# A change to a kernel

A Trainium2 kernel in raw Bass. Each change is traced through the code before it is run; then its result is given, and at the end why.

## The inputs

From the reference program:

~~~python
D_MODEL = 1024
BATCH = 1
SEQ = 512
DEPTH = 1
DEC_BATCH = 8
DEC_SEQ = 4
PAST_LEN = 2048
PAGE_SIZE = 128
N_META = 16
MLA_HEADS = 8
QK_NOPE = 64
QK_ROPE = 32
V_DIM = 64
Q_RANK = 256
KV_RANK = 128
ROPE_THETA = 10000.0
Q_BLOCK = 128
SM_SCALE = (QK_NOPE + QK_ROPE) ** -0.5
ML_HEADS = 4
ML_DH = 128
ML_W = ML_HEADS * ML_DH
CHUNK = 64
MLA_W = MLA_HEADS * V_DIM
MIX_W = MLA_W + ML_W
O_CQ = 0
O_CKV = O_CQ + Q_RANK
O_KR = O_CKV + KV_RANK
O_MQ = O_KR + QK_ROPE
O_MK = O_MQ + ML_W
O_MV = O_MK + ML_W
O_MO = O_MV + ML_W
O_G = O_MO + ML_W
IN_W = O_G + 2 * ML_HEADS
PEER_HEADS = 8
N_KEYS = 128
N_EXPERTS = N_KEYS * N_KEYS
PEER_DQ = 256
PEER_TOPK = 16
PEER_BLOCK = 256
DN_ALPHA = (2.0 * DEPTH) ** 0.25
DN_BETA = (8.0 * DEPTH) ** -0.25
EPS = 1e-5
kernel_name = "hymba_mla_mlstm_peer_step"
~~~

The reference program's inputs, by name, type and shape:

~~~text
x_prompt: float32 [1, 512, 1024]
x_sample: float32 [8, 4, 1024]
cache_ckv: float32 [1, 160, 128, 128]
cache_kpe: float32 [1, 160, 128, 32]
page_table: int32 [8, 16]
state_C: float32 [1, 8, 4, 128, 128]
state_n: float32 [1, 8, 4, 128]
state_m: float32 [1, 8, 4]
meta_tokens: float32 [16, 1024]
ln_in_g: float32 [1024]
ln_in_b: float32 [1024]
w_in: float32 [1, 1024, 2472]
b_gates: float32 [1, 8]
q_norm_g: float32 [1, 256]
w_qb: float32 [1, 256, 768]
kv_norm_g: float32 [1, 128]
w_kvb: float32 [1, 128, 1024]
mh_norm_g: float32 [1, 512]
w_o: float32 [1, 1024, 1024]
ln1_g: float32 [1, 1024]
ln1_b: float32 [1, 1024]
w_pq: float32 [1, 1024, 2048]
sub_keys: float32 [1, 8, 2, 128, 128]
expert_u: float32 [1, 16384, 1024]
expert_v: float32 [1, 16384, 1024]
ln2_g: float32 [1, 1024]
ln2_b: float32 [1, 1024]
~~~

## The kernel

This version passes the check below. Parts that the changes do not touch are left out, as marked.

~~~python
from contextlib import ExitStack
import concourse.bass as bass
from concourse import mybir
ALU = mybir.AluOpType
ACT = mybir.ActivationFunctionType
F32 = mybir.dt.float32
F32R = mybir.dt.float32r
I32 = mybir.dt.int32
U32 = mybir.dt.uint32
AX = mybir.AxisListType.X
D = 1024
KD = D // 128
NS = 32
SB, SS = 8, 4
NPR = 528
NT = NS + NPR
TR = 112
TI = NT // TR
ST = TI - 1
S0 = ST * TR
GW = (S0, TR)
# ... lines 22 to 27 left out
NH, NOPE, ROPE, VD = 8, 64, 32, 64
MH, DH = 4, 128
QR, KVR = 256, 128
SM_SCALE = float((NOPE + ROPE) ** -0.5)
PAGES, PAGE = 16, 128
PH, NK, TOPK = 8, 128, 16
# ... lines 34 to 40 left out
Z0W = QR + KVR + ROPE + 2 * MH
CONSTS = dict(ident=128, iota=128, ones=128, mask=TI * NT, ltd0=TR, ltdc=TR, lt01=TR, ltz=TR, smask=SB * NS, sellast=128,
              lsel=NS, selb=SB, lastb=SB, pmask=1, cos=TI * 16, sin=TI * 16)
VECS = dict(qg=QR, kvg=KVR, mhg=MH * DH, bg=2 * MH, m0=TI * MH)
def offsets(table, at=0):
# ... lines 46 to 50 left out
CO, C_END = offsets(CONSTS)
VO, V_END = offsets(VECS, C_END)
SMALL = V_END
NB = 2
RING = 6
SLOW = 4
LATE = 16
HALF = TD // 2
NHALF = 2 * ND
EARLY = NHALF - 1
XT0 = 5608
H0 = XT0 + KD * NT
TOP = 53000
def build(nc, x, consts, vecs, lnin, ln1, ln2, w_in, w_qb, w_uk, w_uv, w_o, w_pq, sub_keys,
          eu, ev, euv, cache, pages, ct0, nt0,
          o_y, o_ckv, o_kpe, o_c, o_n, o_m, o_cs, o_ns):
    with ExitStack() as ctx:
        ps = ctx.enter_context(nc.psum_tensor("ps", [128, 8, 512], F32))
        ptab = ctx.enter_context(nc.sbuf_tensor("ptab", [1, SB * PAGES], I32))
        def sem(name):
# ... lines 71 to 76 stand in the diff
        whole.close()
        def view(off, *dims, rows=128, r0=0):
            n = 1
            for d in dims:
                n *= d
            a = lo[r0:r0 + rows, off:off + n] if off < H0 else hi[r0:r0 + rows, off - H0:off - H0 + n]
            if len(dims) == 1:
                return a
            if len(dims) == 2:
                return a.rearrange("p (a b) -> p a b", a=dims[0])
            if len(dims) == 3:
                return a.rearrange("p (a b c) -> p a b c", a=dims[0], b=dims[1])
            return a.rearrange("p (a b c d) -> p a b c d", a=dims[0], b=dims[1], c=dims[2])
        def const(name, *dims, rows=128):
            off, n = (CO | VO)[name]
            return view(off, *(dims or (n,)), rows=rows)
        ident, iota, ones = const("ident"), const("iota"), const("ones")
# ... lines 94 to 110 left out
        gat = small(TI, 2 * MH)
        gabs, glog = small(TI, MH), small(TI, MH)
        lf, cum, cs = small(TI, MH), small(TI, MH), small(TI, MH)
# ... lines 114 to 120 left out
        ssq = small(TI, 2)
# ... lines 122 to 126 left out
        hT = view(XT0, KD, NT)
        cs_bc = view(XT0, MH, NT)
        wexp = view(XT0 + MH * NT, MH, NT, rows=TR)
        hid = view(H0, TI, D, rows=TR)
# ... lines 131 to 133 left out
        tt = view(TT0, 8, NT)
        MQ0 = TT0 + 8 * NT
        mqT = view(MQ0, MH, NT)
        Z0 = MQ0 + MH * NT
        z0 = view(Z0, TI, Z0W, rows=TR)
        ZK = Z0 + TI * Z0W
# ... lines 140 to 152 stand in the diff
        QRK = QRT + 2 * NT
        qrk = view(QRK, TI, NH * ROPE, rows=TR)
        QL = QRK + TI * NH * ROPE
        qlT = view(QL, NH, NT)
# ... lines 157 to 159 left out
        WUK = 51876
        wuk, wuv = view(WUK, 4, 128), view(WUK + 512, NH * VD)
# ... lines 162 to 174 left out
        dg = view(XT0 + MH * NT, 2, MH, TR, rows=TR)
# ... lines 176 to 285 left out
        def rounded(name, at, *dims):
            if at > placed[0]:
                ctx.enter_context(nc.sbuf_tensor(f"before_{name}", [128, at - placed[0]], F32))
# ... lines 289 to 292 left out
            return ctx.enter_context(nc.sbuf_tensor(name, [128, *dims], F32R))
# ... lines 294 to 304 left out
        hl = [rounded("hl0", 52388, ND * TD)[:, :], hl1]
        assert SPARE + D + 2 * ND * TD <= STG and 52388 + ND * TD <= TOP
# ... lines 307 to 313 stand in the diff
            "mla_s mla_max mla_exp mla_p mla_tps mla_pt mla_o mla_done "
            "inter_ps numt_done numi_ps inter_done ml_m ml_w ml_qk ml_p ml_tps ml_pt ml_num ml_h hvar hstd ml_gated "
# ... lines 316 to 318 left out
            "keep_done wo_in ln1_in row_out xm_ps xm_done wo_ps res_done pq_in0 pq_in1 pq_ps pq_done sc_ps sc_done l1_done "
            "tk_lin tk_exp tk_pick tr_ps tr_done oh_done gm_ps ev_done gs0 gs1 "
# ... lines 321 to 334 stand in the diff
            return slice(G0[n], G0[n] + GW[n])
        def bc(ap, axis, n):
            return ap.unsqueeze(axis).broadcast_to(ap.shape[:axis] + [n] + ap.shape[axis:]) if isinstance(ap.shape, list) \
                else ap.unsqueeze(axis).broadcast_to(list(ap.shape[:axis]) + [n] + list(ap.shape[axis:]))
        block = ctx.enter_context(nc.Block())
        @block.sync
        def _(sp):
            sp.dma_start(hid[:, 0, :], x[0:TR, :]).then_inc(s["x0_in"], 16)
# ... lines 343 to 366 stand in the diff
                with sp.Fori(0, HP // 4) as kq:
                    for r in range(4):
                        page = sp.value_load(ptab[0:1, bass.ds(kq * 4 + (b * PAGES + r), 1)], min_val=0, max_val=cache.shape[0] - 1)
                        sp.dma_start(even[b % 2][:, bass.ds(kq * 4 + r, 1), :].rearrange("p a c -> p (a c)"),
                                     cache[bass.ds(page, 1)].rearrange("a k c -> (a k) c")).then_inc(c_in[b % 2], 16)
# ... lines 372 to 377 stand in the diff
            sp.wait_ge(s["out_tok"], 32)
            sp.dma_start(wo, w_o).then_inc(s["wo_in"], 16)
# ... lines 380 to 390 left out
            sp.wait_ge(s["pt_in"], 16)
# ... lines 392 to 395 left out
            for i in range(ST):
                sp.wait_ge(s["ln_done"], TI + i + 1)
                sp.dma_start(hrow[tile(i), :], hid[:, i, :]).then_inc(s["row_out"], 16)
            for b in range(2, SB):
                if b in (3, 5):
                    sp.wait_ge(s["pq_ps"], 4 * (b - 1) // 2)
# ... lines 402 to 408 stand in the diff
            for n in range(2):
                sp.dma_start(ln1b[n], ln1[0:TR, n, :]).then_inc(s["ln1_in"], 16)
            sp.wait_ge(s["l1_done"], 1)
            sp.dma_start(wob[0], w_o[:, :, 512:1024]).then_inc(pq_in[0], 16)
# ... lines 413 to 416 left out
            def load_u(blk, p):
                sp.dma_start(uraw[p], eu[blk].rearrange("p k e -> p (k e)")).then_inc(u_in[p], 16)
            table = gates.rearrange("(d e) (b t) -> e d b t", d=NHALF, t=HALF)
            def load_gates(pair, p):
                src = table[:, :, bass.ds(pair * 2, 2), :]
                sp.dma_start(gt[p], src.rearrange("e d b t -> e d (b t)")).then_inc(g_in[p], 16)
# ... lines 423 to 440 left out
            for p in range(2):
                src = table[:, 0:EARLY, p * 2:p * 2 + 2, :]
# ... lines 443 to 473 left out
            sp.dma_start(yt, hrow[DS:S0, :].rearrange("(n p) d -> p n d", p=TD)).then_inc(s["ln2_in"], 16)
            with sp.Fori(12, NK // 4) as j:
                four(j)
            sp.wait_ge(s["ln_done"], 2 * TI + 1)
            sp.dma_start(o_y[AT:DS, :], gsum[0:FT, :]).then_inc(s["out_y"], 16)
            sp.wait_ge(s["ln_done"], 2 * TI + 2)
            sp.dma_start(o_y[S0:NT, :], hidb[0:TR, :]).then_inc(s["out_y"], 16)
            sp.dma_start(o_y[AT - MORE:AT, :], hidb[TR:128, :]).then_inc(s["out_y"], 16)
            for n in range(ND):
                sp.wait_ge(s["ln_done"], 2 * TI + 3 + n)
# ... lines 484 to 486 left out
        def _(pe):
            pe.wait_ge(s["ident_in"], 16)
            def hidden_transposes(n):
                i = n % TI
                pe.wait_ge(s["ln_done"], n + 1)
                if n >= 2:
                    pe.wait_ge(s["ht_done"], n - 1)
                for k in range(KD):
                    last = nc.tensor.transpose(ps[:, 4 + 2 * (n % 2) + k // 4, (k % 4) * TR:(k % 4 + 1) * TR],
# ... lines 496 to 525 stand in the diff
                srcs = [z0[:, i, QR:QR + KVR], kp4[:, i].rearrange("p a r -> p (a r)"), z0[:, i, 0:128], z0[:, i, 128:256]]
                for n, src in enumerate(srcs):
                    nc.tensor.transpose(ps[:, a, n * TR:(n + 1) * TR], src, ident[0:TR, 0:TR])
                for h in range(MH):
# ... lines 530 to 555 stand in the diff
                    pe.wait_ge(s["qrt_done"], i - 1)
                for n in range(2):
                    last = nc.tensor.transpose(ps[:, 4 + i % 2, n * TR:(n + 1) * TR], qrk[:, i, n * 128:(n + 1) * 128],
# ... lines 559 to 565 left out
            pe.wait_ge(s["consts_in"], 32)
            pe.wait_ge(s["lf_ready"], 1)
            for t in range(TI):
                for u in range(t + 1):
                    m = const("ltd0" if t == ST else "ltdc", rows=TR) if u == t else \
                        const("ltz", rows=TR) if t == ST else \
# ... lines 572 to 596 stand in the diff
                last.then_inc(s["mla_s"], 1)
            def turn(src, i):
# ... lines 599 to 602 left out
            def mla_turn(j):
# ... lines 604 to 606 left out
                turn(sbuf_s[j % 3], j // NH).then_inc(s["mla_tps"], 1)
            def mla_values(j):
# ... lines 609 to 612 left out
                for t in range(i + 1):
                    last = nc.tensor.matmul(ps[:, 6 + j % 2, 0:TR], z0[:, t, QR:QR + KVR], sbuf_pt[:, j % 2, tile(t)],
                                            start=(t == 0), stop=(t == i))
                last.then_inc(s["mla_o"], 1)
# ... lines 617 to 628 stand in the diff
                                     mqT[:, h, S0 + 4 * b:S0 + 4 * b + 4], start=True, stop=True)
            for h in range(MH):
                last = nc.tensor.matmul(ps[0:NS, 6, 256 + h * SB:256 + (h + 1) * SB], mqT[:, h, S0:S0 + NS], nst[:, h, :],
# ... lines 632 to 638 left out
            def ml_scores(n):
# ... lines 640 to 642 left out
                nk = TR * (i + 1)
# ... lines 644 to 728 left out
            def keys(b):
# ... lines 730 to 732 left out
                bank, q = 2, pqT[:, b % 2, :]
# ... lines 734 to 852 left out
            for g in range(ND * TD // 4):
# ... lines 854 to 858 left out
                n, at = g // 2 % 2, 4 * (g % 2)
# ... lines 860 to 901 left out
        def _(act):
            steps = [0]
            def step(ins):
                steps[0] += 1
                ins.then_inc(s["act_step"], 1)
                act.wait_ge(s["act_step"], steps[0])
            def copy(out, in_):
                return nc.scalar.activation(out, in_, ACT.Copy)
# ... lines 910 to 915 left out
            def root(i, n, rows=TR):
                act.wait_ge(s["var_ready"], n + 1)
                nc.scalar.activation(rstd[0:rows, i:i + 1], rs1[0:rows], ACT.Sqrt).then_inc(s["std_ready"], 1)
            def hidden_copies(n):
                i = n % TI
                act.wait_ge(s["ht_ps"], n + 1)
                for a in range(2):
                    last = copy(hTb[:, 4 * a:4 * a + 4, 0:TR] if n == TI + ST else hT[:, 4 * a:4 * a + 4, tile(i)],
# ... lines 924 to 969 stand in the diff
                last = copy(sbuf_pt[:, par, 0:n], ps[0:TR, 4, 0:n])
                if i == 4:
                    last = copy(sbuf_pt[:, par, n:n + TR], ps[0:TR, 5, 0:TR])
                return last
            def mla_pt(j):
# ... lines 975 to 977 left out
                pt_copy(j // NH, j % 2).then_inc(s["mla_pt"], 1)
            for j in range(NJ + 2):
                if j < NJ:
                    act.wait_ge(s["mla_max"], j + 1)
                    nk = TR * (j // NH + 1)
                    nc.scalar.activation(sbuf_s[j % 3][:, 0:nk], sbuf_s[j % 3][:, 0:nk], ACT.Exp, bias=nb[:, j % 3],
# ... lines 984 to 989 stand in the diff
                    act.wait_ge(s["ml_num"], n - 1)
                pt_copy(n // MH, n % 2).then_inc(s["ml_pt"], 1)
            for i in range(TI):
                nk = TR * (i + 1)
                act.wait_ge(s["ml_m"], i + 1)
                for h in range(MH):
                    nc.scalar.activation(wexp[:, h, 0:nk], wexp[:, h, 0:nk], ACT.Exp, bias=nm[:, i, h:h + 1]).then_inc(s["ml_w"], 1)
                nc.scalar.activation(emm[:, i, :], mabs[:, i, :], ACT.Exp, scale=-1.0)
                nc.scalar.activation(am[:, i, :], am[:, i, :], ACT.Exp).then_inc(s["ml_w"], 1)
# ... lines 999 to 1001 left out
                nc.scalar.activation(rs4, rs4, ACT.Sqrt).then_inc(s["hstd"], 1)
            act.wait_ge(s["ws_lin"], 1)
            nc.scalar.activation(wsp, wsp, ACT.Exp).then_inc(s["ws_exp"], 1)
            act.wait_ge(s["sws_lin"], 1)
            nc.scalar.activation(wss, wss, ACT.Exp).then_inc(s["sws_exp"], 1)
# ... lines 1007 to 1080 left out
            def gates_copy(g):
# ... lines 1082 to 1085 left out
                at = 4 * (g % (HALF // 4))
# ... lines 1087 to 1154 left out
        def _(pool):
# ... lines 1156 to 1169 left out
            for n in range(first + SLOTS):
# ... lines 1171 to 1180 left out
                at = idxg[:, n:n + 1] if n < first else idxs[:, n - first:n - first + 1]
# ... lines 1182 to 1184 left out
        def _(dve):
            steps = [0]
            v = nc.vector
            def step(ins):
                steps[0] += 1
                ins.then_inc(s["dve_step"], 1)
                dve.wait_ge(s["dve_step"], steps[0])
# ... lines 1192 to 1200 left out
                v.scalar_tensor_tensor(row, row, rstd[0:r, i:i + 1], b[0:r], ALU.mult, ALU.add).then_inc(s["ln_done"], 1)
            dve.wait_ge(s["x0_in"], 16)
            dve.wait_ge(s["ln_in"], 16)
            for i in range(TI):
                if i == 1:
                    dve.wait_ge(s["x_in"], 16)
                layer_norm(hid[:, i, :], i, i, lnv[:, 0, :], lnv[:, 1, :])
            dve.wait_ge(s["consts_in"], 32)
            dve.wait_ge(s["z_done"], TI)
# ... lines 1210 to 1214 left out
            v.tensor_scalar(ssq[:, :, 1], ssq[:, :, 1], 1.0 / QR, 1e-6, ALU.mult, ALU.add).then_inc(s["ssq_ready"], 1)
# ... lines 1216 to 1225 left out
            dve.wait_ge(s["rms_std"], 1)
            step(v.reciprocal(ssq, ssq))
            for i in range(TI):
                ckv, cq = z0[:, i, QR:QR + KVR], z0[:, i, 0:QR]
# ... lines 1230 to 1237 stand in the diff
                ci, si = bc(cos[:, i, :], 1, NH), bc(sin[:, i, :], 1, NH)
                v.tensor_tensor(rqt[:, 0], a, ci, ALU.mult)
# ... lines 1240 to 1250 left out
            dve.wait_ge(s["q_done"], 29)
# ... lines 1252 to 1255 left out
            for n in range(4):
                o = 32 * n
# ... lines 1258 to 1273 stand in the diff
                    .then_inc(s["dg_ready"], 1)
            def mla_max(j):
                nk = TR * (j // NH + 1)
# ... lines 1277 to 1283 stand in the diff
            def mla_norm(j):
                nk = TR * (j // NH + 1)
                dve.wait_ge(s["mla_exp"], j + 1)
                step(v.reciprocal(rrec[:, j % 3], rsum[:, j % 3]))
                v.tensor_scalar(sbuf_s[j % 3][:, 0:nk], sbuf_s[j % 3][:, 0:nk], rrec[:, j % 3], None, ALU.mult)\
                    .then_inc(s["mla_p"], 1)
            def mla_copy(j):
# ... lines 1291 to 1298 stand in the diff
                if 1 <= j <= NJ:
# ... lines 1300 to 1305 stand in the diff
                                 bc(const("selb", rows=NS), 1, MH), ALU.mult))
            step(v.tensor_reduce(nqs, nq, AX, ALU.add))
            dve.wait_ge(s["numi_ps"], 1)
            v.tensor_copy(numi, ps[0:NS, 7, :].rearrange("p (h v) -> p h v", h=MH)).then_inc(s["inter_done"], 1)
            dve.wait_ge(s["csbc_done"], TI)
            v.tensor_copy(tts, tt[:, 0:2, S0:S0 + NS])
            v.tensor_copy(zs, z0[0:NS, ST, QR:QR + KVR]).then_inc(s["keep_done"], 1)
            m0 = const("m0", TI, MH, rows=TR)
            for i in range(TI):
                nk = TR * (i + 1)
# ... lines 1316 to 1324 left out
                v.tensor_tensor(am[:, i, :], m0[:, i, :], mm[:, i, :], ALU.subtract).then_inc(s["ml_m"], 1)
                for h in range(MH):
# ... lines 1327 to 1329 left out
                    src = ps[0:TR, 2 * (n % 2):2 * (n % 2) + 2, :].rearrange("p a b -> p (a b)")[:, 0:nk]
# ... lines 1331 to 1347 left out
                v.tensor_tensor(hbuf, num, bc(rden, 2, DH), ALU.mult).then_inc(s["ml_h"], 1)
# ... lines 1349 to 1358 left out
                for h in range(MH):
                    ins = v.tensor_scalar(hbuf[:, h, :], hbuf[:, h, :], mvh[:, h, 0:1], rs4[:, h:h + 1],
                                          ALU.subtract, ALU.mult)
# ... lines 1362 to 1367 stand in the diff
            step(v.tensor_copy(nml, ps[:, 7, 0:MH]))
            v.tensor_tensor(wsp, cs, bc(nml[0:TR, :], 1, TI), ALU.subtract).then_inc(s["ws_lin"], 1)
            v.tensor_tensor(wss, cs[0:NS, ST, :], mlast, ALU.subtract).then_inc(s["sws_lin"], 1)
            dve.wait_ge(s["ml_pt"], TI * MH)
            v.tensor_tensor(sR, bc(am[0:NS, ST, :], 2, SB), bc(const("lastb", rows=NS), 1, MH), ALU.mult).then_inc(s["sel_ready"], 1)
            dve.wait_ge(s["ws_exp"], 1)
            v.tensor_scalar(wsp[:, ST, :], wsp[:, ST, :], const("pmask", rows=TR), None, ALU.mult).then_inc(s["wsp_done"], 1)
# ... lines 1375 to 1386 left out
            v.tensor_tensor(wsb, bc(wss, 2, SB), bc(const("selb", rows=NS), 1, MH), ALU.mult).then_inc(s["wsb_done"], 1)
# ... lines 1388 to 1410 left out
            def residual(i, g, norm):
                for n in range(2):
                    dve.wait_ge(s["wo_ps"], 2 * i + n + 1)
                    seg = hid[:, i, n * 512:(n + 1) * 512]
                    v.scalar_tensor_tensor(seg, seg, ALPHA, ps[0:TR, (2 * i + n) % 4 if i < ST else 4 + n, :], ALU.mult, ALU.add)\
                        .then_inc(s["res_done"], 1)
# ... lines 1417 to 1422 stand in the diff
                for vals, idx, src, scratch in quads:
                    ins = v.max(vals[:, 0:8], src)
# ... lines 1425 to 1519 left out
            def dense_keys(n):
                at = 2 * TOPK * n
# ... lines 1522 to 1543 left out
            def sm_shift(b):
# ... lines 1545 to 1550 left out
                v.tensor_tensor(p[:, 0:PAGES, :], ps[:, 3, :].rearrange("p (g q) -> p g q", q=NS), bc(m, 1, PAGES),
                                ALU.subtract).then_inc(s["sm_sub"], 1)
            def sm_out(b):
# ... lines 1554 to 1558 left out
                v.tensor_tensor(olB[:, :, 4 * b:4 * b + 4], ps[:, 6, 0:NS].rearrange("p (h t) -> p h t", h=NH),
                                ssum.rearrange("p (h t) -> p h t", h=NH), ALU.mult).then_inc(s["sm_done"], 1)
            for b in range(SB + 1):
# ... lines 1562 to 1573 left out
                    sm_shift(b)
# ... lines 1575 to 1581 stand in the diff
                if b in (3, 5, 7):
# ... lines 1583 to 1596 left out
            def low_part(p, n):
                dve.wait_ge(s["uh_done"], n)
                v.tensor_tensor(ul[p], uraw[p], as32(uh[p]), ALU.subtract).then_inc(s["ul_done"], 1)
            def low_value(p, n, n_free):
# ... lines 1601 to 1603 left out
                v.tensor_tensor(vl[p], vb[p], as32(vh[p]), ALU.subtract).then_inc(s["vl_done"], 1)
# ... lines 1605 to 1610 left out
            for q in range(ND * TD // 8):
# ... lines 1612 to 1628 left out
                at = slice(t % HALF, t % HALF + 8)
# ... lines 1630 to 1684 left out
            def pair_sums(j, p, early, off, gates_of):
                at = j * SLOW + 2 * p if early else j * RING + (2 * p - (RING - SLOW) * LATE)
# ... lines 1687 to 1773 left out
def kernel(**inputs):
# ... lines 1775 to 1788 left out
    vecs = np.concatenate([rows(a[n])[:, 0] for n in ("q_norm_g", "kv_norm_g", "mh_norm_g", "b_gates")] + [m0], axis=1)
# ... lines 1790 to 1794 left out
    w_in = np.stack([tiles(c) for c in order])
# ... lines 1796 to 1807 left out
    ins = dict(
# ... lines 1809 to 1812 left out
        pages=a["page_table"].reshape(1, -1).astype(np.int32),
# ... lines 1814 to 1821 left out
        args.append(nc.dram_tensor(name, v.shape, mybir.dt.from_np(v.dtype), kind="ExternalInput").ap())
    for name, shape in outs.items():
        args.append(nc.dram_tensor(name, shape, F32, kind="ExternalOutput").ap())
# ... lines 1825 to 1835 left out
~~~

## The check

Each version is built for the chip and then run in the instruction-level simulator with its race detector on. The run must end, and the outputs must be finite and agree with the reference within bounds. A version can fail by a data race, a semaphore race, a deadlock, NaN or inf, wrong values, a read of memory that it has not written, or a refusal by the build. The simulator fills memory that was never written with NaN and refuses most reads of bytes that still belong to an earlier tile.

## Change 1, to the kernel above

~~~diff
--- before.py
+++ after.py
@@ -71,6 +71,7 @@
             return ctx.enter_context(nc.semaphore(name))
         gates = nc.dram_tensor("gates", [NHALF * NK, NK * HALF], F32, kind="Internal").ap()
         hrow = nc.dram_tensor("hrow", [S0, D], F32, kind="Internal").ap()
+        hkeep = nc.dram_tensor("hkeep", [NT, D], F32, kind="Internal").ap()
         whole = ExitStack()
         lo = whole.enter_context(nc.sbuf_tensor("lo", [128, H0], F32))
         hi = whole.enter_context(nc.sbuf_tensor("hi", [128, TOP - H0], F32))
@@ -140,13 +141,12 @@
         zkvo = view(ZK, 3, TI, 512, rows=TR)
         zk, zv, zo = zkvo[:, 0], zkvo[:, 1], zkvo[:, 2]
         W0 = ZK + 3 * TI * 512
-        wring = view(W0, 2, KD, 512)
+        wring = [view(at, KD, 512) for at in (W0, W0 + KD * 512, H0)]
         olA, olB = view(W0, NH, S0), view(51492, NH, TR)
-        WQB = 38256
-        wqb = view(WQB, 2, NH * (NOPE + ROPE))
+        wqb = view(ZK + 2 * TI * 512, 2, NH * (NOPE + ROPE))
         Q0 = W0 + 2 * KD * 512
         qnT = view(Q0, 4, NT)
-        sbuf_s = [view(at, NT, rows=TR) for at in (Q0, Q0 + NT, WQB)]
+        sbuf_s = [view(at, NT, rows=TR) for at in (Q0, Q0 + NT, H0 + KD * 512)]
         sbuf_pt = view(Q0 + 2 * NT, 2, NT, rows=TR)
         QRT = Q0 + 4 * NT
         qrT = view(QRT, 2, NT)
@@ -307,7 +307,7 @@
         def as32(ap):
             return ap.bitcast(F32)
         s = {n: sem(n) for n in (
-            "x0_in x_in ident_in consts_in ln_in w_in0 w_in1 uk_in ct_in dve_step act_step "
+            "x0_in x_in ident_in consts_in ln_in w_in0 w_in1 w_in2 uk_in ct_in dve_step act_step "
             "var_ready std_ready ln_done ht_ps ht_done z_ps z_done ssq_ready rms_std "
             "tok_done tt_ps tt_done q_ps q_done rot_done qrt_ps qrt_done qrc_ready qrs_ps qs_ready "
             "ls_abs ls_log lf_ready cum_ps dg_ready dg_ps csbc_done "
@@ -321,14 +321,23 @@
             "u_in0 u_in1 v_in0 v_in1 vh_done vl_done hh_done hl_done g_in0 g_in1 r_in0 r_in1 r_in2 r_in3 r_in4 r_in5 "
             "s_ps a_done h_done y_ps uh_done ul_done xh_done xl_done dot_done gg_done hk_done acc_done ln2_in hg_in gsum_done pt_in "
             "out_tok out_c out_cs out_y").split()}
-        w_in_sem, pq_in, u_in, g_in = ([a, b] for a, b in (
-            (s["w_in0"], s["w_in1"]), (s["pq_in0"], s["pq_in1"]), (s["u_in0"], s["u_in1"]), (s["g_in0"], s["g_in1"])))
+        pq_in, u_in, g_in = ([a, b] for a, b in (
+            (s["pq_in0"], s["pq_in1"]), (s["u_in0"], s["u_in1"]), (s["g_in0"], s["g_in1"])))
         gs = [s["gs0"], s["gs1"]]
         v_in = [s[f"v_in{n}"] for n in range(NB)]
         r_in = [s[f"r_in{n}"] for n in range(RING)]
         c_in, d_in = [s[f"c_in{n}"] for n in range(2)], [s[f"d_in{n}"] for n in range(2)]
         NJ = TI * NH
+        NZ = 4 * TI + 2 * MH
+        ZM, ZV, ZO = 2 * TI, 2 * TI + 2 * MH, 3 * TI + 2 * MH
+        FILL, SPREAD = 2, 21
         PICKS = (0, 8, 56)
+        def spans(p, nk):
+            cut = 512 - 64 * p
+            out = [(0, min(nk, cut), p, 64 * p)]
+            return out + [(cut, nk, p + 1, 0)] if nk > cut else out
+        def scores_at(p, nk):
+            return ps[0:TR, 0:3, :].rearrange("p a b -> p (a b)")[:, 576 * p:576 * p + nk]
         def tile(i):
             return slice(i * TR, (i + 1) * TR)
         def group(n):
@@ -343,24 +352,32 @@
             sp.dma_start(lnv, lnin[0:TR]).then_inc(s["ln_in"], 16)
             sp.dma_start(ident, consts[:, 0:128]).then_inc(s["ident_in"], 16)
             sp.dma_start(hid[:, 1:TI, :], x[TR:NT, :].rearrange("(i p) d -> p i d", p=TR)).then_inc(s["x_in"], 16)
-            for c in range(5):
-                if c >= 2:
-                    sp.wait_ge(s["z_ps"], TI * (c - 1))
-                sp.dma_start(wring[:, c % 2], w_in[c]).then_inc(w_in_sem[c % 2], 16)
-                if c == 0:
-                    sp.dma_start(lo[:, 128:C_END], consts[:, 128:C_END]).then_inc(s["consts_in"], 16)
-                    sp.dma_start(lo[:, C_END:V_END], vecs).then_inc(s["consts_in"], 16)
-                    sp.dma_start(ptab[:, :], pages).then_inc(s["pt_in"], 16)
+            sp.dma_start(wring[0], w_in[0]).then_inc(s["w_in0"], 16)
+            sp.dma_start(lo[:, 128:C_END], consts[:, 128:C_END]).then_inc(s["consts_in"], 16)
+            sp.dma_start(lo[:, C_END:V_END], vecs).then_inc(s["consts_in"], 16)
+            sp.dma_start(ptab[:, :], pages).then_inc(s["pt_in"], 16)
+            sp.dma_start(wring[1], w_in[1]).then_inc(s["w_in1"], 16)
             sp.dma_start(wuk, w_uk).then_inc(s["uk_in"], 16)
             sp.dma_start(wuv, w_uv).then_inc(s["uk_in"], 16)
-            sp.wait_ge(s["z_ps"], 4 * TI)
             sp.dma_start(wqb, w_qb).then_inc(s["uk_in"], 16)
+            for i in range(TI):
+                sp.wait_ge(s["ln_done"], i + 1)
+                sp.dma_start(hkeep[tile(i), :], hid[:, i, :]).then_inc(s["row_out"], 16)
+            sp.wait_ge(s["z_ps"], TI)
+            sp.dma_start(wring[0], w_in[4]).then_inc(s["w_in0"], 16)
+            sp.wait_ge(s["row_out"], 16 * TI)
+            sp.wait_ge(s["ht_ps"], TI)
+            sp.dma_start(wring[2], w_in[3]).then_inc(s["w_in2"], 16)
+            sp.wait_ge(s["z_ps"], 2 * TI)
+            sp.dma_start(wring[1], w_in[2]).then_inc(s["w_in1"], 16)
             sp.wait_ge(s["tok_done"], 1)
             sp.dma_start(o_ckv.rearrange("(i p) c -> p i c", p=TR), z0[:, :, QR:QR + KVR]).then_inc(s["out_tok"], 16)
             sp.dma_start(o_kpe.rearrange("(i p) c -> p i c", p=TR),
                          z0[:, :, QR + KVR:QR + KVR + ROPE]).then_inc(s["out_tok"], 16)
             sp.wait_ge(s["qs_ready"], 1)
             sp.dma_start(nst, nt0).then_inc(s["ct_in"], 16)
+            sp.wait_ge(s["z_ps"], NZ)
+            sp.dma_start(hid[:, 0:ST, :], hkeep[0:S0, :].rearrange("(i p) d -> p i d", p=TR)).then_inc(s["x_in"], 16)
             sp.wait_ge(s["mla_s"], NJ)
             sp.dma_start(ct, ct0).then_inc(s["ct_in"], 16)
             def load_pages(b):
@@ -372,6 +389,7 @@
             def load_queries(m, p):
                 sp.dma_start(wpq[p] if m < 4 else wob[p], w_pq[m % 4]).then_inc(pq_in[p], 16)
             sp.wait_ge(s["mla_tps"], NJ)
+            sp.dma_start(hid[:, ST, :], hkeep[S0:NT, :]).then_inc(s["x_in"], 16)
             load_queries(0, 0)
             sp.wait_ge(s["keep_done"], 1)
             sp.wait_ge(s["ml_qk"], TI * MH)
@@ -402,7 +420,7 @@
                     load_queries((b + 1) // 2, (b + 1) // 2 % 2)
                 sp.wait_ge(s["sm_o"], b - 1)
                 load_pages(b)
-            sp.wait_ge(s["row_out"], 16 * ST)
+            sp.wait_ge(s["row_out"], 16 * (TI + ST))
             sp.dma_start(hidb[TR:128, :], hrow[AT - MORE:AT, :]).then_inc(s["hg_in"], 16)
             sp.wait_ge(s["pq_ps"], 2 * PH)
             sp.dma_start(woa, w_o[:, :, 0:512]).then_inc(pq_in[1], 16)
@@ -496,30 +514,40 @@
                                                hid[:, i, k * 128:(k + 1) * 128], ident[0:TR, 0:TR])
                 last.then_inc(s["ht_ps"], 1)
             hidden_transposes(0)
-            for g in range(4 * TI + 2 * MH):
-                c, i = (g // TI, g % TI) if g < 4 * TI else (4, TI - 1)
-                if g + 1 < TI:
-                    hidden_transposes(g + 1)
-                if i == 0 or g == 4 * TI:
-                    pe.wait_ge(w_in_sem[c % 2], 16 * (c // 2 + 1))
-                pe.wait_ge(s["ht_done"], i + 1)
+            def z_tile(g, bank, w, n):
+                i = g % TI if g < ZM else (g - ZV) % TI
+                for k in range(KD):
+                    last = nc.tensor.matmul(ps[0:TR, bank, 0:n], hT[:, k, tile(i)], w[:, k, 0:n],
+                                            start=(k == 0), stop=(k == KD - 1))
+                last.then_inc(s["z_ps"], 1)
+            def z_first(g):
+                if g % TI == 0:
+                    pe.wait_ge(s["w_in0"] if g == 0 else s["w_in1"], 16)
+                if g < TI:
+                    pe.wait_ge(s["ht_done"], g + 1)
                 if g >= 4:
                     pe.wait_ge(s["z_done"], g - 3)
+                z_tile(g, g % 4, wring[g // TI], Z0W if g < TI else 512)
+            def z_query(g):
+                h, n = (g - ZM) // 2, g % 2
+                if g == ZM:
+                    pe.wait_ge(s["w_in0"], 32)
+                pe.wait_ge(s["z_done"], g - 1)
                 for k in range(KD):
-                    if c == 0:
-                        last = nc.tensor.matmul(ps[0:TR, g % 4, 0:Z0W], hT[:, k, tile(i)], wring[:, 0, k, 0:Z0W],
-                                                start=(k == 0), stop=(k == KD - 1))
-                    elif c < 4:
-                        last = nc.tensor.matmul(ps[0:TR, g % 4, :], hT[:, k, tile(i)], wring[:, c % 2, k, :],
-                                                start=(k == 0), stop=(k == KD - 1))
-                    else:
-                        h, n = (g - 4 * TI) // 2, g % 2
-                        last = nc.tensor.matmul(ps[:, g % 4, 0:GW[n]], wring[:, 0, k, h * 128:(h + 1) * 128],
-                                                hT[:, k, group(n)], start=(k == 0), stop=(k == KD - 1))
+                    last = nc.tensor.matmul(ps[:, n, 0:GW[n]], wring[0][:, k, h * 128:(h + 1) * 128], hT[:, k, group(n)],
+                                            start=(k == 0), stop=(k == KD - 1))
                 last.then_inc(s["z_ps"], 1)
-            pe.wait_ge(s["tok_done"], 1)
-            pe.wait_ge(s["ht_done"], TI)
-            for i in range(TI):
+            def z_late(g):
+                if g == ZV:
+                    pe.wait_ge(s["w_in1"], 32)
+                if g == ZO:
+                    pe.wait_ge(s["w_in2"], 16)
+                pe.wait_ge(s["z_done"], g)
+                z_tile(g, 3, wring[1] if g < ZO else wring[2], 512)
+            def token_turn(i):
+                pe.wait_ge(s["tok_done"], 1)
+                pe.wait_ge(s["ht_done"], TI)
+                pe.wait_ge(s["z_done"], TI + i + 1)
                 if i >= 2:
                     pe.wait_ge(s["tt_done"], i - 1)
                 a, b = 4 + 2 * (i % 2), 5 + 2 * (i % 2)
@@ -530,26 +558,50 @@
                     last = nc.tensor.transpose(ps[:, b, h * TR:(h + 1) * TR], zk[:, i, h * 128:(h + 1) * 128],
                                                ident[0:TR, 0:TR])
                 last.then_inc(s["tt_ps"], 1)
+            def latents(g0, g1):
+                for g in range(g0, g1):
+                    if g >= 2:
+                        pe.wait_ge(s["q_done"], g - 1)
+                    bank = 2 + g % 2
+                    if g < 8:
+                        for k in range(2):
+                            last = nc.tensor.matmul(ps[:, bank, 0:GW[g % 2]], wqb[:, k, (g // 2) * 128:(g // 2 + 1) * 128],
+                                                    tt[:, 2 + k, group(g % 2)], start=(k == 0), stop=(k == 1))
+                    elif g < 13:
+                        for k in range(2):
+                            last = nc.tensor.matmul(ps[0:TR, bank, 0:NH * ROPE], tt[:, 2 + k, tile(g - 8)],
+                                                    wqb[:, k, 512:768], start=(k == 0), stop=(k == 1))
+                    else:
+                        h, n = (g - 13) // 2, (g - 13) % 2
+                        o = 64 * (h % 2)
+                        last = nc.tensor.matmul(ps[:, bank, 0:GW[n]], wuk[o:o + 64, h // 2, :], qnT[o:o + 64, h // 2, group(n)],
+                                                start=True, stop=True)
+                    last.then_inc(s["q_ps"], 1)
+            for g in range(TI):
+                if g + 1 < TI:
+                    hidden_transposes(g + 1)
+                z_first(g)
+            for g in range(TI, 2 * TI):
+                z_first(g)
+                if g >= TI + 2:
+                    token_turn(g - TI - 2)
+            z_query(ZM)
+            token_turn(3)
+            z_query(ZM + 1)
+            token_turn(4)
+            z_query(ZM + 2)
             pe.wait_ge(s["uk_in"], 48)
             pe.wait_ge(s["tt_done"], TI)
-            pe.wait_ge(s["z_done"], 28)
-            for g in range(29):
-                if g >= 4:
-                    pe.wait_ge(s["q_done"], g - 3)
-                if g < 8:
-                    for k in range(2):
-                        last = nc.tensor.matmul(ps[:, g % 4, 0:GW[g % 2]], wqb[:, k, (g // 2) * 128:(g // 2 + 1) * 128],
-                                                tt[:, 2 + k, group(g % 2)], start=(k == 0), stop=(k == 1))
-                elif g < 13:
-                    for k in range(2):
-                        last = nc.tensor.matmul(ps[0:TR, g % 4, 0:NH * ROPE], tt[:, 2 + k, tile(g - 8)],
-                                                wqb[:, k, 512:768], start=(k == 0), stop=(k == 1))
-                else:
-                    h, n = (g - 13) // 2, (g - 13) % 2
-                    o = 64 * (h % 2)
-                    last = nc.tensor.matmul(ps[:, g % 4, 0:GW[n]], wuk[o:o + 64, h // 2, :], qnT[o:o + 64, h // 2, group(n)],
-                                            start=True, stop=True)
-                last.then_inc(s["q_ps"], 1)
+            latents(0, 4)
+            z_query(ZM + 3)
+            latents(4, 8)
+            z_query(ZM + 4)
+            latents(8, 13)
+            z_query(ZM + 5)
+            latents(13, 21)
+            z_query(ZM + 6)
+            latents(21, 29)
+            z_query(ZM + 7)
             for i in range(TI):
                 pe.wait_ge(s["rot_done"], i + 1)
                 if i >= 2:
@@ -572,25 +624,24 @@
                         const("lt01", rows=TR) if u == ST else ones[0:TR, 0:TR]
                     last = nc.tensor.matmul(ps[0:TR, 7, t * MH:(t + 1) * MH], m, lf[:, u, :], start=(u == 0), stop=(u == t))
             last.then_inc(s["cum_ps"], 1)
-            for i in range(TI):
+            pe.wait_ge(s["q_done"], 29)
+            pe.wait_ge(s["z_done"], ZV)
+            pe.wait_ge(s["qrt_done"], TI)
+            pe.wait_ge(s["qs_ready"], 1)
+            def spread_sums(i):
                 pe.wait_ge(s["dg_ready"], i + 1)
-                if i == 0:
-                    pe.wait_ge(s["qrt_done"], TI)
-                if i >= 2:
-                    pe.wait_ge(s["csbc_done"], i - 1)
-                nc.tensor.matmul(ps[:, 4 + i % 2, 0:MH * TR], ones[0:TR, :], dg[:, i % 2].rearrange("p h t -> p (h t)"),
+                pe.wait_ge(s["z_done"], NZ)
+                if i >= 1:
+                    pe.wait_ge(s["csbc_done"], i)
+                nc.tensor.matmul(ps[:, 3, 0:MH * TR], ones[0:TR, :], dg[:, i % 2].rearrange("p h t -> p (h t)"),
                                  start=True, stop=True).then_inc(s["dg_ps"], 1)
-            pe.wait_ge(s["q_done"], 29)
-            pe.wait_ge(s["csbc_done"], TI)
-            pe.wait_ge(s["qs_ready"], 1)
             def mla_scores(j):
                 i, h = divmod(j, NH)
                 if j >= 2:
                     pe.wait_ge(s["mla_max"], j - 1)
                 o = 32 * (h % 4)
-                nk = TR * (i + 1)
-                for lo, hi in ((0, min(nk, 512)),) + (((512, nk),) if nk > 512 else ()):
-                    out = ps[0:TR, 2 * (j % 2) + lo // 512, 0:hi - lo]
+                for lo, hi, bank, at in spans(j % 2, TR * (i + 1)):
+                    out = ps[0:TR, bank, at:at + hi - lo]
                     nc.tensor.matmul(out, qlT[:, h, tile(i)], tt[:, 0, lo:hi], start=True, stop=False)
                     last = nc.tensor.matmul(out, qrT[o:o + 32, h // 4, tile(i)], tt[o:o + 32, 1, lo:hi],
                                             start=False, stop=True, tile_position=(o, 0))
@@ -617,12 +668,17 @@
             for j in range(NJ + 3):
                 if j < NJ:
                     mla_scores(j)
+                if j % FILL == 0 and ZV + j // FILL < NZ:
+                    z_late(ZV + j // FILL)
+                if SPREAD <= j < SPREAD + TI:
+                    spread_sums(j - SPREAD)
                 if 2 <= j < NJ + 2:
                     mla_turn(j - 2)
                 if j >= 3:
                     mla_values(j - 3)
             pe.wait_ge(s["ct_in"], 32)
             pe.wait_ge(s["mla_done"], NJ)
+            pe.wait_ge(s["csbc_done"], TI)
             for h in range(MH):
                 for b in range(SB):
                     nc.tensor.matmul(ps[:, 6, h * NS + 4 * b:h * NS + 4 * b + 4], ct[:, h * SB + b, :],
@@ -924,46 +980,68 @@
                                 ps[:, 4 + 2 * (n % 2) + a, 0:4 * TR].rearrange("p (k t) -> p k t", k=4))
                 last.then_inc(s["ht_done"], 1)
             norm_roots(0)
-            for g in range(28):
+            def z_copy(g):
                 act.wait_ge(s["z_ps"], g + 1)
-                c, i = g // TI, g % TI
-                if c == 0:
-                    ins = copy(z0[:, i, :], ps[0:TR, g % 4, 0:Z0W])
-                elif c == 1:
-                    ins = nc.scalar.activation(zk[:, i, :], ps[0:TR, g % 4, :], ACT.Copy, scale=float(DH ** -0.5))
-                elif c == 2:
-                    ins = copy(zv[:, i, :], ps[0:TR, g % 4, :])
-                elif c == 3:
-                    ins = nc.scalar.activation(zo[:, i, :], ps[0:TR, g % 4, :], ACT.Sigmoid)
+                if g < TI:
+                    ins = copy(z0[:, g, :], ps[0:TR, g % 4, 0:Z0W])
+                elif g < ZM:
+                    ins = nc.scalar.activation(zk[:, g - TI, :], ps[0:TR, g % 4, :], ACT.Copy, scale=float(DH ** -0.5))
+                elif g < ZV:
+                    ins = copy(mqT[:, (g - ZM) // 2, group(g % 2)], ps[:, g % 2, 0:GW[g % 2]])
+                elif g < ZO:
+                    ins = copy(zv[:, g - ZV, :], ps[0:TR, 3, :])
                 else:
-                    ins = copy(mqT[:, (g - 20) // 2, group(g % 2)], ps[:, g % 4, 0:GW[g % 2]])
+                    ins = copy(zo[:, g - ZO, :], ps[0:TR, 3, :])
                 ins.then_inc(s["z_done"], 1)
-            act.wait_ge(s["ssq_ready"], 1)
-            nc.scalar.activation(ssq, ssq, ACT.Sqrt).then_inc(s["rms_std"], 1)
-            for i in range(TI):
+            def token_copies(i):
                 act.wait_ge(s["tt_ps"], i + 1)
                 for a in range(2):
                     last = copy(tt[:, 4 * a:4 * a + 4, tile(i)],
                                 ps[:, 4 + 2 * (i % 2) + a, 0:4 * TR].rearrange("p (k t) -> p k t", k=4))
                 last.then_inc(s["tt_done"], 1)
-            for g in range(29):
-                act.wait_ge(s["q_ps"], g + 1)
-                if g < 8:
-                    ins = copy(qnT[:, g // 2, group(g % 2)], ps[:, g % 4, 0:GW[g % 2]])
-                elif g < 13:
-                    ins = copy(qrk[:, g - 8, :], ps[0:TR, g % 4, 0:NH * ROPE])
-                else:
-                    ins = copy(qlT[:, (g - 13) // 2, group((g - 13) % 2)], ps[:, g % 4, 0:GW[(g - 13) % 2]])
-                ins.then_inc(s["q_done"], 1)
+            def latent_copies(g0, g1):
+                for g in range(g0, g1):
+                    act.wait_ge(s["q_ps"], g + 1)
+                    bank = 2 + g % 2
+                    if g < 8:
+                        ins = copy(qnT[:, g // 2, group(g % 2)], ps[:, bank, 0:GW[g % 2]])
+                    elif g < 13:
+                        ins = copy(qrk[:, g - 8, :], ps[0:TR, bank, 0:NH * ROPE])
+                    else:
+                        ins = copy(qlT[:, (g - 13) // 2, group((g - 13) % 2)], ps[:, bank, 0:GW[(g - 13) % 2]])
+                    ins.then_inc(s["q_done"], 1)
+            for g in range(TI + 1):
+                z_copy(g)
+            act.wait_ge(s["ssq_ready"], 1)
+            nc.scalar.activation(ssq, ssq, ACT.Sqrt).then_inc(s["rms_std"], 1)
+            for g in range(TI + 1, 2 * TI):
+                z_copy(g)
+                if g >= TI + 2:
+                    token_copies(g - TI - 2)
+            z_copy(ZM)
+            token_copies(3)
+            z_copy(ZM + 1)
+            token_copies(4)
+            act.wait_ge(s["ls_abs"], 1)
+            step(nc.scalar.activation(glog, gabs, ACT.Exp, scale=-1.0))
+            nc.scalar.activation(glog, glog, ACT.Ln, bias=1.0).then_inc(s["ls_log"], 1)
+            z_copy(ZM + 2)
+            latent_copies(0, 4)
+            z_copy(ZM + 3)
+            latent_copies(4, 8)
+            z_copy(ZM + 4)
+            latent_copies(8, 13)
+            z_copy(ZM + 5)
+            latent_copies(13, 21)
+            z_copy(ZM + 6)
+            latent_copies(21, 29)
+            z_copy(ZM + 7)
             for i in range(TI):
                 act.wait_ge(s["qrt_ps"], i + 1)
                 copy(qrT[:, :, tile(i)], ps[:, 4 + i % 2, 0:2 * TR].rearrange("p (k t) -> p k t", k=2)).then_inc(s["qrt_done"], 1)
-            act.wait_ge(s["ls_abs"], 1)
-            step(nc.scalar.activation(glog, gabs, ACT.Exp, scale=-1.0))
-            nc.scalar.activation(glog, glog, ACT.Ln, bias=1.0).then_inc(s["ls_log"], 1)
-            for i in range(TI):
+            def spread_copy(i):
                 act.wait_ge(s["dg_ps"], i + 1)
-                copy(cs_bc[:, :, tile(i)], ps[:, 4 + i % 2, 0:MH * TR].rearrange("p (h t) -> p h t", h=MH))\
+                copy(cs_bc[:, :, tile(i)], ps[:, 3, 0:MH * TR].rearrange("p (h t) -> p h t", h=MH))\
                     .then_inc(s["csbc_done"], 1)
             def pt_copy(i, par):
                 n = min(i + 1, 4) * TR
@@ -984,6 +1062,12 @@
                                          scale=SM_SCALE, accum_out=rsum[:, j % 3]).then_inc(s["mla_exp"], 1)
                 if j >= 2:
                     mla_pt(j - 2)
+                if j % FILL == 0 and ZV + j // FILL < NZ:
+                    z_copy(ZV + j // FILL)
+                if SPREAD <= j < SPREAD + TI:
+                    spread_copy(j - SPREAD)
+            act.wait_ge(s["z_done"], NZ)
+            nc.scalar.activation(zo, zo, ACT.Sigmoid).then_inc(s["z_done"], 1)
             def ml_pt(n):
                 act.wait_ge(s["ml_tps"], n + 1)
                 if n >= 2:
@@ -1230,8 +1314,14 @@
                 v.scalar_tensor_tensor(ckv, ckv, ssq[:, i, 0:1], const("kvg", rows=TR), ALU.mult, ALU.mult)
                 ins = v.scalar_tensor_tensor(cq, cq, ssq[:, i, 1:2], const("qg", rows=TR), ALU.mult, ALU.mult)
             ins.then_inc(s["tok_done"], 1)
+            step(v.tensor_tensor(gat, z0[:, :, QR + KVR + ROPE:Z0W], bc(const("bg", rows=TR), 1, TI), ALU.add))
+            v.scalar_tensor_tensor(gabs, gat[:, :, MH:2 * MH], -1.0, gat[:, :, MH:2 * MH], ALU.mult, ALU.max).then_inc(s["ls_abs"], 1)
+            step(v.tensor_scalar(lf, gat[:, :, MH:2 * MH], 0.0, None, ALU.min))
+            dve.wait_ge(s["ls_log"], 1)
+            v.tensor_tensor(lf, lf, glog, ALU.subtract).then_inc(s["lf_ready"], 1)
             dve.wait_ge(s["q_done"], 13)
             dve.wait_ge(s["ln_done"], TI)
+            dve.wait_ge(s["row_out"], 16 * TI)
             for i in range(TI):
                 qv = qrk[:, i, :].rearrange("p (h r) -> p h r", h=NH)
                 a, b = qv[:, :, 0:16], qv[:, :, 16:32]
@@ -1258,16 +1348,11 @@
                 ins = v.tensor_copy(qrz[o:o + 32, :, n, :].rearrange("p b (h t) -> p b h t", h=NH),
                                     ps[o:o + 32, 6, 0:256].rearrange("p (h b t) -> p b h t", h=NH, b=SB))
             ins.then_inc(s["qs_ready"], 1)
-            step(v.tensor_tensor(gat, z0[:, :, QR + KVR + ROPE:Z0W], bc(const("bg", rows=TR), 1, TI), ALU.add))
-            v.scalar_tensor_tensor(gabs, gat[:, :, MH:2 * MH], -1.0, gat[:, :, MH:2 * MH], ALU.mult, ALU.max).then_inc(s["ls_abs"], 1)
-            step(v.tensor_scalar(lf, gat[:, :, MH:2 * MH], 0.0, None, ALU.min))
-            dve.wait_ge(s["ls_log"], 1)
-            v.tensor_tensor(lf, lf, glog, ALU.subtract).then_inc(s["lf_ready"], 1)
             dve.wait_ge(s["cum_ps"], 1)
             step(v.tensor_copy(cum, ps[0:TR, 7, 0:TI * MH].rearrange("p (i h) -> p i h", i=TI)))
             step(v.tensor_tensor(cs, gat[:, :, 0:MH], cum, ALU.subtract))
-            dve.wait_ge(s["z_ps"], 28)
-            for i in range(TI):
+            def spread_factors(i):
+                dve.wait_ge(s["z_ps"], NZ)
                 if i >= 2:
                     dve.wait_ge(s["dg_ps"], i - 1)
                 v.tensor_tensor(dg[:, i % 2], bc(ident[0:TR, 0:TR], 1, MH), bc(cs[:, i, :], 2, TR), ALU.mult)\
@@ -1277,7 +1362,7 @@
                 dve.wait_ge(s["mla_s"], j + 1)
                 if j >= 3:
                     dve.wait_ge(s["mla_tps"], j - 2)
-                src = ps[0:TR, 2 * (j % 2):2 * (j % 2) + 2, :].rearrange("p a b -> p (a b)")[:, 0:nk]
+                src = scores_at(j % 2, nk)
                 step(v.tensor_tensor_reduce(sbuf_s[j % 3][:, 0:nk], src, mask[:, j // NH, 0:nk], 1.0, -3e38,
                                             ALU.add, ALU.max, mx1[:, j % 3]))
                 v.tensor_scalar(nb[:, j % 3], mx1[:, j % 3], -SM_SCALE, None, ALU.mult).then_inc(s["mla_max"], 1)
@@ -1291,8 +1376,6 @@
                 dve.wait_ge(s["mla_o"], j + 1)
                 i, h = divmod(j, NH)
                 v.tensor_copy(olA[:, h, tile(i)] if i < ST else olB[:, h, :], ps[:, 6 + j % 2, 0:TR]).then_inc(s["mla_done"], 1)
-            dve.wait_ge(s["dg_ps"], TI)
-            dve.wait_ge(s["z_done"], 28)
             for j in range(NJ + 4):
                 if j < NJ:
                     mla_max(j)
@@ -1300,6 +1383,10 @@
                     mla_norm(j - 1)
                 if j >= 4:
                     mla_copy(j - 4)
+                if SPREAD - 1 <= j < SPREAD - 1 + TI:
+                    spread_factors(j - SPREAD + 1)
+            dve.wait_ge(s["dg_ps"], TI)
+            dve.wait_ge(s["z_done"], NZ)
             dve.wait_ge(s["inter_ps"], 1)
             v.tensor_copy(numT, ps[:, 6, 0:128].rearrange("p (h t) -> p h t", h=MH)).then_inc(s["numt_done"], 1)
             step(v.tensor_tensor(nq, ps[0:NS, 6, 256:288].rearrange("p (h b) -> p h b", h=MH),
@@ -1362,6 +1449,7 @@
                 step(ins)
                 hf = hbuf.rearrange("p h v -> p (h v)")
                 step(v.tensor_tensor(hf, hf, const("mhg", rows=TR), ALU.mult))
+                dve.wait_ge(s["z_done"], NZ + 1)
                 v.tensor_tensor(zo[:, i, :] if i < ST else zos, zo[:, i, :], hf, ALU.mult).then_inc(s["ml_gated"], 1)
             dve.wait_ge(s["mlast_ps"], 1)
             v.tensor_copy(mlast, ps[0:NS, 7, 8:8 + MH])
@@ -1417,6 +1505,7 @@
                 dve.wait_ge(s["res_done"], 2 * i + 2)
                 layer_norm(hid[:, i, :], i, TI + i, *norm)
             dve.wait_ge(s["ln1_in"], 32)
+            dve.wait_ge(s["x_in"], 48)
             for i in range(ST):
                 residual(i, 0, (ln1v[:, 0, :], ln1v[:, 1, :]))
             def top16(quads):
@@ -1575,7 +1664,7 @@
                 if b >= 1:
                     ranks(2 * b - 2, (2,))
                 if b == 2:
-                    dve.wait_ge(s["row_out"], 16 * ST)
+                    dve.wait_ge(s["row_out"], 16 * (TI + ST))
                     dve.wait_ge(s["ht_done"], TI + ST)
                 if b in (2, 4, 6):
                     head_sums(dense_tiles, b - 2)
~~~

### Trace

1. Hunks, in order.
- DRAM `hkeep` [560,1024].
- `wring` becomes three views (W0, W0+4096, H0). `wqb` moves to ZK+5120, and `sbuf_s[2]` to H0+4096.
- New semaphore `w_in2`. Constants NZ=28, ZM=10, ZV=18, ZO=23, FILL=2, SPREAD=21. New helpers `spans` and `scores_at`.
- SP: new order of weight loads, saves to `hkeep` (`row_out`), two restores of `hid` (`x_in`), and shifted `row_out` waits.
- PE: z tiles split into first, query and late, interleaved with `token_turn` and `latents`. Spread sums use bank 3, and scores use banks 0 to 2.
- ACT: matching copy order; `zo` is copied raw and gets one Sigmoid at the end, which adds one to `z_done`.
- DVE: gate logs move earlier, spread factors enter the MLA loop, `scores_at` is the read, and there are new waits on `row_out`, `z_done` and `x_in`.

2. Moved SBUF views. H0 = 5608+4480 = 10088. `hid` is 10088..15208, `wring[2]` is 10088..14184 (tiles 0 to 3 exactly), and `sbuf_s[2]` is 14184..14744 (inside tile 4). Does the load of `wring[2]` destroy live rows? SP waits `row_out` 16*TI = 80 (all five saves landed) and `ht_ps` TI (all transposes read). DVE waits 80 as well, before the score loop writes `sbuf_s[2]`. The saves share one semaphore, but 80 is the full total. The restore of tiles 0 to 3 follows `sp.wait_ge(s["z_ps"], NZ)`, and that of tile 4 follows `mla_tps` NJ. DVE then waits `x_in` 48 = three DMAs before `residual`. Closed by these counts.

3. `wqb` spans 1536 words from the start of `zo`. It is read by `latents` g<13, while `zo` is first written by `z_copy(23)`, which ACT reaches after `latent_copies(21, 29)`. The two uses are ordered. `olA` at W0 (3584 words) reuses `wring[0]`; its last reader is `z_query(17)`, and PE waits `z_done` ZV before any score. `wring[1]` begins 4096 words after W0, clear of `olA`. The homes of `rqt`, `nst` and `lnv` are in left-out lines.

4. Weight semaphores. The second load on `w_in0` is issued after `z_ps` 5, hence after PE passed 16; PE then waits 32. The second on `w_in1` is issued after `z_ps` 10, and PE waits 32 at g=18. No wait can be met by the wrong load.

5. Banks of the first part. `z_first` uses g%4. `z_query(10)` uses bank 0 after `z_done` 9, so tile 8 is copied; `z_query(11)` uses bank 1 after 10, so tile 9 is copied; g=12 waits 11, so g=10 is copied. `latents` use banks 2 and 3: the last tiles there are 6 and 7, covered by `z_done` 11, and later ones wait `q_done` g-1, so the same bank's predecessor is copied. Token turns in banks 4 to 7 wait `ht_done` TI and then `tt_done` i-1. Clean.

6. Can the new order deadlock? `token_turn(0)` follows `z_first(7)` and needs `tok_done`. ACT copies g=0..5, then waits `ssq_ready`, for which DVE needs only `z_done` 5. `z_query(10)` needs `z_done` 9, that is `z_copy(8)`, preceded by `token_copies(0)`, already issued by PE. `latents` g=2 needs `q_done` 1, copied after `z_copy(12)`, which PE issued first. DVE blocks on `ls_log`, which ACT issues after `token_copies(4)`; PE needs nothing from DVE for those. No cycle.

7. Late tiles run at j=0,2,...,18 in bank 3, each waiting `z_done` g. ACT copies them in the same trips, after `mla_pt(j-2)`, whose turn PE issues in trip j. PE at j+2 waits for that copy only. Spread runs at j=21..25: DVE makes factor i at j=20+i after `z_ps` 28, so `dg` and `cs_bc` overwrite `hT` only when its last read is done. `csbc_done` i is issued by ACT at 20+i. These close, and `csbc_done` TI guards the later use of bank 3.

8. Sigmoid: ACT waits `z_done` 28, rewrites `zo`, and raises 29. DVE waits NZ+1 before `zo[:, i, :]`. The read follows the in-place write.

9. Score banks, first trips. j=0: nk=112, p=0 gives bank 0 at 0..112. j=1: p=1, cut=448, so bank 1 at 64..176. Up to i=3, nk=448: even j stays in bank 0 at 0..448, and odd j in bank 1 at 64..512. `scores_at(1)` begins at flat 576 = bank 1 column 64, so addresses agree. Even and odd are in different banks here.

10. Last trips, i=4, nk=560, j=32..39. Even j: bank 0 at 0..512 and bank 1 at 0..48. Odd j: bank 1 at 64..512 and bank 2 at 0..112. Both parities now occupy bank 1, on partitions 0..112, in disjoint columns. Is PE's write ordered after DVE's read of the other parity? The guard is `pe.wait_ge(s["mla_max"], j - 1)`. For j=33 it asks for 32, so `mla_max(31)` is done and nothing is said of `mla_max(32)`.

11. Other orders before scores(33): trip 32 on PE ends with `mla_turn(30)` and `mla_values(29)`. By its name and call, the turn needs the probabilities of 30 (its wait is left out), which DVE makes in `mla_norm(30)`, after `mla_max(31)` and before `mla_max(32)`. So even that leaves `mla_max(32)` free. It starts on `mla_s` 33 and reads bank 0 and then bank 1 at 0..48, while scores(33) writes bank 1 at 64..512. At j=32, likewise, PE's second span writes bank 1 at 0..48 with `mla_max(31)` possibly still reading bank 1. The pattern repeats through j=39.

12. The removed source, `2 * (j % 2)`, gave each parity its own two banks, so the j-1 guard sufficed; with three banks it does not. The Trainium skill's PSUM page says a TensorE write and a VectorE read of one bank and 32-partition quadrant at once is a collision, disjoint columns included, and asks for guarding by bank. Accumulation itself is unharmed: the groups on PE are sequential, and `start` clears bits, not data, so finite numbers would not change by flags.

13. Weighing: everything else traced is closed by a count. The sharing of bank 1 in the last eight heads is unordered on any schedule, and overlap is likely because double buffering is meant to run scores(j) beside `mla_max(j-1)`. The forecast is a PSUM bank conflict between PE and DVE, reported first around j=32 or 33. The remaining doubt is whether the detector works by bank or only by overlapping bytes.

Verdict before the run: it fails with a data race (chance of passing: 29 in 100).

### Result

The version failed with a data race.

~~~text
PsumBankConflict: PSUM bank conflict (core 0): PE WRITE(ps) and the earlier PE WRITE(ps) both use PSUM bank 1, partitions 0-31, and nothing orders them: the earlier instruction is PE instruction #580 and engine PE is only synchronized with PE instructions through #574. PSUM collision: two Tensor Engine matmuls from different row tiles (stationary operands at SBUF partitions 96 and 0, tiling mode 32x128) write the same PSUM bank quadrant (partitions 0-111 and 0-111) without ordering. The PE array runs different row tiles of one tiling mode concurrently; on trn2 this is NRT error 1004 (PSUM_COLLISION) at 4 or more fp32 columns per matmul and silently wrong sums at 1-2 columns.
Prior Instruction I-2261 :  PE Matmult out=[dt.float32@ps_set+576:[[4096, 112], [1, 448]]] in=[dt.float32@hi_set+4127280:[[42912, 32], [1, 448]], dt.float32@hi_set+4154568:[[42912, 32], [1, 112]]] start_tensor_calc=False stop_tensor_calc=True tile_size=(32, 128) tile_position=(96, 0)  update:S[mla_s]++1
Current Instruction I-2278 :  PE Matmult out=[dt.float32@ps_set+512:[[4096, 112], [1, 48]]] in=[dt.float32@hi_set+8240:[[42912, 32], [1, 48]], dt.float32@hi_set+34568:[[42912, 32], [1, 112]]] start_tensor_calc=False stop_tensor_calc=True tile_size=(32, 128) tile_position=(0, 0)  update:S[mla_s]++1
~~~

## Trying a fix

The message names two PE writes, not the PE and DVE pair of step 11. I-2261 is the rope matmul of `mla_scores(31)`: h=7 gives o=96, and its 448 columns start at 576, bank 1. I-2278 is the second-span rope matmul of `mla_scores(32)`: h=0 gives o=0, and its 48 columns start at 512, also bank 1. `spans` lets even trips reach bank 1 once nk=560, yet `pe.wait_ge(s["mla_max"], j - 1)` at j=32 waits only for head 30. PE queue order does not separate different row tiles of one tiling mode. Every later trip has the same gap, against DVE's read too. A repair must put all of head j-1 before scores(j) when i is ST. `mla_max` j does so, since DVE reaches that count after `mla_s` j; it also leaves banks 0 to 2 as chosen.

~~~diff
--- before.py
+++ after.py
@@ -639,5 +639,5 @@
                 i, h = divmod(j, NH)
                 if j >= 2:
-                    pe.wait_ge(s["mla_max"], j - 1)
+                    pe.wait_ge(s["mla_max"], j if i == ST else j - 1)
                 o = 32 * (h % 4)
                 for lo, hi, bank, at in spans(j % 2, TR * (i + 1)):
~~~

For j=32 to 39 the wait covers both the previous head's PE writes and DVE's read of bank 1. It cannot close a cycle: `mla_max(j-1)` needs `mla_s` j and `mla_tps` j-3, both issued by PE before trip j. Earlier heads keep separate banks. The remaining risk is a fault after trip 32, such as left-out mLSTM use of `sbuf_s[2]` or the restored `hid`. That is possible but less likely than a pass. Chance of passing: 77 in 100.

The patched version passed the check.

The run confirms that the wait removes the reported conflict and closes no cycle; the patched version was not run on a chip. It cures the fault, giving up the overlap of scores(j) with `mla_max(j-1)` in eight trips. "A repair must put all of head j-1 before scores(j)" is too strong: bank 3 is free after `csbc_done` TI, so odd trips from 27 on could use banks 2 and 3. Trip 31 has to be among them, because trip 32 writes bank 1. The forecast's risk about mLSTM guessed at left-out lines.

## Why change 1 failed

The deciding rule, in the message and on the Trainium skill's PSUM page: matmuls of different row tiles must not access one bank at once, whatever their columns. Before the change, `2 * (j % 2)` kept the parities in separate banks, so `mla_max` j-1 covered every sharer.

On a chip, full-array matmuls stand between the two writes, so that exact overlap was not run. The same missing order lets PE write bank 1 while `mla_max(31)` reads it, which the skill page measures as a collision with wrong data.

The trace in hindsight. The right lines and trip, but a different pair: steps 10 and 11 found bank 1 shared with too old a guard, and the message names two PE writes, not PE against DVE.

Step 12's "the groups on PE are sequential" does not cover the pair in the message: they are issued in order, but the check does not take issue order as synchronization between different row tiles of one tiling mode.

Step 13's "between PE and DVE" is false for the reported conflict; its j=32 fits. That PE/DVE hazard was real but not reported. The patched version has neither: both parities still use bank 1, but from j=32 on PE waits for the previous head's `mla_max`.

The doubt about overlapping bytes is settled for PE pairs: disjoint columns were refused. Steps 3 and 11 leaned partly on left-out lines.

Step 6's "PE needs nothing from DVE for those" is too strong: `token_turn` waits for `tok_done`, which DVE raises. DVE raises it before it waits for `ls_log`, so there is still no cycle.

To carry over. When double-buffered PSUM outputs are repacked so that two buffers share a bank, recheck every guard by bank rather than column, including matmul against matmul where the start partitions of their stationary operands put them in different row tiles.
